# A change to a kernel

A Trainium2 kernel in raw Bass. Each change is traced through the code before it is run; then its result is given, and at the end why.

## The inputs

From the reference program:

~~~python
D_MODEL = 1024
BATCH = 1
SEQ = 512
DEPTH = 2
GRID_W = 64
CTX_LEN = 256
HEAD_DIM = 64
ROPE_THETA = 10000.0
EPS = 1e-6
Q_BLOCK = 128
NEG = -1e30
A_HEADS = 4
A_DQK = 64
A_DV = 2 * A_DQK
B_HEADS = 8
B_KV_HEADS = 2
B_DH = 64
WINDOW = 128
C_HEADS = 8
C_Q_RANK = 256
C_KV_RANK = 128
C_NOPE = 64
C_ROPE = 32
C_DV = 64
D_HEADS = 4
D_DK = 64
D_DV = 128
D_GATE_RANK = 16
D_GATE_TAU = 16.0
D_CHUNK = 64
P_HEADS = 8
P_NKEYS = 128
P_EXPERTS = P_NKEYS * P_NKEYS
P_DKEY = 256
P_TOPK = 16
P_TOK_BLOCK = 128
EVEN_SIZES = (A_HEADS * 2 * A_DQK, A_HEADS * 2 * A_DQK, A_HEADS * A_DV,
              B_HEADS * B_DH, B_KV_HEADS * B_DH, B_KV_HEADS * B_DH)
ODD_SIZES = (C_Q_RANK, C_KV_RANK, C_ROPE,
             D_HEADS * D_DK, D_HEADS * D_DK, D_HEADS * D_DV, D_GATE_RANK, D_GATE_RANK, D_HEADS * D_DV)
EVEN_IN = sum(EVEN_SIZES)
ODD_IN = sum(ODD_SIZES)
kernel_name = "hybrid_diffusion_diffattn_swa_mla_gla_peer"
F32 = jnp.float32
~~~

The reference program's inputs, by name, type and shape:

~~~text
x: float32 [1, 512, 1024]
c: float32 [1, 1024]
ctx: float32 [1, 256, 1024]
c_ctx: float32 [1024]
w_mod: float32 [2, 1024, 6144]
b_mod: float32 [2, 6144]
norm1: float32 [2, 1024]
norm2: float32 [2, 1024]
e_w_in: float32 [1, 1024, 2304]
e_w_out: float32 [1, 1024, 1024]
a_qn: float32 [1, 64]
a_kn: float32 [1, 64]
a_lq1: float32 [1, 64]
a_lk1: float32 [1, 64]
a_lq2: float32 [1, 64]
a_lk2: float32 [1, 64]
a_gn: float32 [1, 128]
b_qn: float32 [1, 64]
b_kn: float32 [1, 64]
b_sink: float32 [1, 8]
o_w_in: float32 [1, 1024, 1984]
o_w_out: float32 [1, 1024, 1024]
c_gq: float32 [1, 256]
c_gkv: float32 [1, 128]
c_wq_up: float32 [1, 256, 768]
c_wkv_up: float32 [1, 128, 1024]
c_qn: float32 [1, 96]
c_kn: float32 [1, 96]
d_wg_f: float32 [1, 16, 256]
d_bg_f: float32 [1, 256]
d_wg_b: float32 [1, 16, 256]
d_bg_b: float32 [1, 256]
d_gn: float32 [1, 128]
p_wq: float32 [2, 1024, 2048]
p_keys: float32 [2, 8, 2, 128, 128]
p_u: float32 [2, 16384, 1024]
p_v: float32 [2, 16384, 1024]
~~~

## The kernel

This version passes the check below. Parts that the changes do not touch are left out, as marked.

~~~python
from contextlib import ExitStack, contextmanager
import numpy as np
import concourse.bass as bass
from concourse import mybir
P = 128
D = 1024
KC = D // P
CTX, SEQ = 256, 512
CT, XT = CTX // P, SEQ // P
NT = CT + XT
TOK = NT * P
BANK = 512
EPS = 1e-6
# ... lines 14 to 16 left out
A_HEADS, A_DQK, A_DV = 4, 64, 128
B_HEADS, B_KV, B_DH = 8, 2, 64
# ... lines 19 to 22 left out
C_HEADS, C_NOPE, C_ROPE, C_DV = 8, 64, 32, 64
C_DQ = C_NOPE + C_ROPE
SOON = 2
G_HEADS, G_DK, G_DV, G_CHUNK, G_RANK, G_TAU = 4, 64, 128, 64, 16, 16.0
CQ, CKV, KPE, DQ, DK, DV, GF, DR = 0, 256, 384, 416, 672, 928, 1440, 1472
ODD_IN = 1984
PH, NK, TOPK = 8, 128, 16
SLOTS = PH * TOPK
# ... lines 31 to 44 left out
def rows(ap, n=P):
    return ap.broadcast_to([n, ap.shape[-1]])
class Memory:
    pass
class Stage:
    def __init__(self, nc, name):
        self.nc, self.name, self.ctx = nc, name, ExitStack()
        self.used = []
# ... lines 53 to 55 left out
        for sem in self.used:
            self.nc.sync.sem_clear(sem)
        return self.ctx.__exit__(*err)
    def sb(self, name, shape, dt=F32):
        return self.ctx.enter_context(self.nc.sbuf_tensor(f"{self.name}_{name}", shape, dt))
    def sem(self, name):
        self.used.append(self.ctx.enter_context(self.nc.semaphore(f"{self.name}_{name}")))
        return self.used[-1]
    def pool_dma_sems(self, m, name, n):
        return [m.ctx.enter_context(self.nc.semaphore(f"{self.name}_{name}{i}")) for i in range(n)]
    def sems(self, name, n):
        return [self.sem(f"{name}{i}") for i in range(n)]
class Table:
    def __init__(self):
        self.items = {}
# ... lines 71 to 74 left out
class Modulation:
    COLS = 4
    def __init__(self, m, a, s, layer, groups, ring, banks):
        self.m, self.a, self.layer, self.groups, self.ring, self.banks = m, a, layer, groups, ring, banks
        self.pieces = KC * len(groups)
        self.w = s.sb("mod_w", [P, ring, self.COLS * BANK])
        self.bias, self.row = s.sb("mod_bias", [P, 2, BANK]), s.sb("mod_row", [P, 2, BANK])
        self.loaded, self.used = s.sems("mod_loaded", ring), s.sem("mod_used")
        self.bias_loaded = s.sems("mod_bias_loaded", 2)
        self.row_ready, self.stored = s.sem("row_ready"), s.pool_dma_sems(m, "mod_stored", 2)
# ... lines 85 to 87 left out
    def load(self, sp, n):
        g, k, q = n // KC, n % KC, n % self.ring
        if n >= self.ring:
            sp.wait_ge(self.used, n - self.ring + 1)
        sp.dma_start(self.w[:, q], self.a["w_mod"][self.layer, self.groups[g], k]).then_inc(self.loaded[q], 16)
        if k == 0:
            if g >= 2:
                sp.wait_ge(self.row_ready, self.COLS * (g - 1))
            for j in range(self.COLS):
                part, cols = self.chunk(g, j)
                sp.dma_start(self.bias[part, g % 2], self.a["b_mod"][self.layer:self.layer + 1, cols].broadcast_to([2, BANK]))\
                    .then_inc(self.bias_loaded[g % 2], 16)
# ... lines 100 to 102 left out
    def tensor(self, pe, n):
        g, k, q = n // KC, n % KC, n % self.ring
        pe.wait_ge(self.loaded[q], 16 * (n // self.ring + 1))
        if k == 0 and g >= len(self.banks):
            pe.wait_ge(self.row_ready, self.COLS * (g - len(self.banks) + 1))
# ... lines 108 to 111 left out
    def vector(self, dve, g):
        dve.wait_ge(self.used, KC * (g + 1))
        dve.wait_ge(self.bias_loaded[g % 2], 16 * self.COLS * (g // 2 + 1))
        if g >= 2:
            dve.wait_ge(self.stored[g % 2], 16 * self.COLS * (g // 2))
        for j in range(self.COLS):
            part, _ = self.chunk(g, j)
            dve.tensor_tensor(self.row[part, g % 2], self.m.ps[part, self.banks[g % len(self.banks)], :], self.bias[part, g % 2], ALU.add)\
                .then_inc(self.row_ready, 1)
    def store(self, queue):
        for g in range(len(self.groups)):
            queue.wait_ge(self.row_ready, self.COLS * (g + 1))
            for j in range(self.COLS):
                part, cols = self.chunk(g, j)
# ... lines 126 to 170 stand in the diff
                dve.reciprocal(den[:, :, :], den[:, :, :])
# ... lines 172 to 179 stand in the diff
                                             op0=ALU.mult, op1=ALU.mult, accum_out=dots[:, n:n + 1])
                dve.tensor_scalar(m.neg_sink[:, :], m.sink[:, :], -1.0, None, ALU.mult)
# ... lines 182 to 260 stand in the diff
def q_of(m, t):
    return m.Qc[:, t, :] if t < CT else m.R[:, t, :]
class InWeights:
    def __init__(self, m, a, s):
        self.m, self.src = m, a["e_w_in"]
        self.w = s.sb("w", [P, 2, 2, KC, BANK // 2])
        self.loaded = s.sems("loaded", 2)
    ORDER = (2, 0, 1, 3, 4)
    def load(self, sp, n):
        for half in range(2):
            c = 2 * self.ORDER[n] + half
            if c < EVEN_IN // 256:
                sp.dma_start(self.w[:, n % 2, half].rearrange("p k n -> p (k n)"), self.src[c]).then_inc(self.loaded[n % 2], 16)
    def prefetch(self, sp):
        for n in range(2):
            self.load(sp, n)
def project_heads(nc, m, a, pre, mods):
# ... lines 278 to 284 left out
    def dst(u):
# ... lines 286 to 292 left out
    with Stage(nc, "ph0") as s:
        sq, ss = s.sb("sq", [P, 2, BANK]), s.sb("ss", [P, 2, 8])
        gains = s.sb("gains", [P, 4, HD])
        cos, sin = s.sb("cos", [P, XT, HD]), s.sb("sin", [P, XT, HD])
        near, far = s.sb("near", [P, 2, 8, HD]), s.sb("far", [P, 2, 8, HD])
        tables_loaded, used = s.sem("tables_loaded"), s.sem("used")
# ... lines 299 to 304 stand in the diff
            return x[:, 0:groups(u) * HD].rearrange("p (g d) -> p g d", d=HD)
        roped = [u for u in range(N_NORM) if units[u][1] >= CT]
        with nc.Block() as block:
            @block.sync
            def _(sp):
                for c in range(4):
                    sp.dma_start(gains[:, c, :], rows(a[gain_of[c]])).then_inc(tables_loaded, 16)
                for tab, name in ((cos, "rope_ab_cos"), (sin, "rope_ab_sin")):
                    sp.dma_start(tab[:, :, :], a[name].rearrange("(t p) d -> p t d", p=P)[:, CT:NT, :]).then_inc(tables_loaded, 16)
                done_loads = 0
                for n in range(2, len(ORDER)):
                    sp.wait_ge(used, n - 1)
                    pre.load(sp, n)
                    while done_loads < mods.pieces and (done_loads < 6 * n - 8 or n == len(ORDER) - 1):
                        mods.load(sp, done_loads)
                        done_loads += 1
            @block.tensor
            def _(pe):
                for u, (n, t) in enumerate(units):
# ... lines 324 to 329 stand in the diff
                        mm = pe.matmul(m.ps[:, u % 4, 0:halves * 256], m.hT[:, k, t * P:(t + 1) * P],
                                       pre.w[:, n % 2, 0:halves, k, :], start=(k == 0), stop=(k == KC - 1))
                    mm.then_inc(done, 1)
                    if t == NT - 1:
                        pe.drain()
                        pe.sem_inc(used, 1)
                    if MOD_AT <= u < MOD_AT + mods.pieces:
                        mods.tensor(pe, u - MOD_AT)
            @block.scalar
            def _(act):
                def square(u):
                    act.wait_ge(done, u + 1)
# ... lines 342 to 349 left out
                def values(u):
                    n, t = units[u]
                    act.wait_ge(done, u + 1)
                    if ORDER[n] == 3:
                        act.copy(dst(u)[:, 2 * HD:BANK], m.ps[:, u % 4, 2 * HD:BANK]).then_inc(copied, 1)
                    else:
                        act.copy(dst(u), m.ps[:, u % 4, 0:256]).then_inc(free[u % 4], 1)
# ... lines 357 to 364 left out
            def _(dve):
                def total(u):
# ... lines 367 to 369 left out
                    dve.tensor_reduce(ss[:, u % 2, 0:groups(u)], heads(sq[:, u % 2], u), AX.X, ALU.add).then_inc(summed, 1)
                def scale(u):
# ... lines 372 to 381 left out
                    if c == 3:
                        dve.wait_ge(copied, u - 3 * NT + 1)
                        dve.sem_inc(free[u % 4], 1)
                    dve.tensor_tensor(x, x, gains[:, c, :].unsqueeze(1).broadcast_to([P, g, HD]), ALU.mult)
                    dve.drain()
                    if u in roped:
                        dve.sem_inc(scaled, 1)
                        f, tab = far[:, u % 2, 0:g, :], sin[:, units[u][1] - CT, :].unsqueeze(1).broadcast_to([P, g, HD])
                        for e in range(2):
                            dve.tensor_tensor(pairs(f, e), pairs(x, 1 - e), pairs(tab, e), ALU.mult)
                def rotate(u):
                    if u in roped:
                        g = groups(u)
# ... lines 395 to 400 stand in the diff
                        total(u)
                    if u:
                        dve.drain()
                        scale(u - 1)
                    if u >= 2:
# ... lines 406 to 411 left out
            def _(pool):
                pool.wait_ge(tables_loaded, 96)
                for i, u in enumerate(roped):
                    g = groups(u)
                    pool.wait_ge(scaled, i + 1)
                    if i >= 2:
                        pool.wait_ge(rotated, i - 1)
                    pool.tensor_tensor(near[:, u % 2, 0:g, :], heads(dst(u), u),
                                       cos[:, units[u][1] - CT, :].unsqueeze(1).broadcast_to([P, g, HD]), ALU.mult)\
                        .then_inc(near_ready, 1)
                mods.store(pool)
class Turns:
    def __init__(self, m, s, bank):
        self.m, self.bank = m, bank
        heads = lambda t: [(m.KV[:, t, KA:KA + 512], 4), (m.KV[:, t, KB:KB + P], 1)] \
            + [(q_of(m, t)[:, c * BANK:(c + 1) * BANK], 4) for c in range(2)]
        self.first = [part for t in range(CT) for part in heads(t)]
        self.rest = [part for t in range(CT, NT) for part in heads(t)]
        self.turned, self.copied = s.sem("part_turned"), s.sems("part_copied", 2)
        self.rest_turned, self.rest_copied = s.sem("rest_turned"), s.sem("rest_copied")
        self.at = {"turn": Table(), "copy": Table()}
        for n in range(len(self.rest)):
            self.at["turn"].put(3 + 6 * n, n)
            self.at["copy"].put(5 + 6 * n, n)
    def turn(self, pe, part, bank):
        x, blocks = part
        for j in range(blocks):
            tr = pe.transpose(self.m.ps[:, bank, j * P:(j + 1) * P], x[:, j * P:(j + 1) * P], self.m.ident[:, :])
        return tr
    def begin_tensor(self, pe):
        for n, part in enumerate(self.first):
            self.turn(pe, part, n).then_inc(self.turned, 1)
        for q in range(2):
            pe.wait_ge(self.copied[q], len(self.first) // 2)
    def begin_copy(self, eng, copy, parity):
        for n in range(parity, len(self.first), 2):
            x, blocks = self.first[n]
            eng.wait_ge(self.turned, n + 1)
            copy(x, self.m.ps[:, n, 0:blocks * P]).then_inc(self.copied[parity], 1)
    def tensor(self, pe, slot):
        for n in self.at["turn"](slot):
            if n:
                pe.wait_ge(self.rest_copied, n)
            self.turn(pe, self.rest[n], self.bank).then_inc(self.rest_turned, 1)
    def scalar(self, act, slot):
        for n in self.at["copy"](slot):
            x, blocks = self.rest[n]
            act.wait_ge(self.rest_turned, n + 1)
            act.copy(x, self.m.ps[:, self.bank, 0:blocks * P]).then_inc(self.rest_copied, 1)
class HeadUnits:
    def __init__(self, m, s, units, begin, probs, probsT, width, s_bank, s_banks, t_bank, o_bank):
        self.m, self.units, self.probs, self.probsT = m, units, probs, probsT
        self.top, self.bias, self.den, self.rec, self.sunk = (
            s.sb(x, [P, 2, 2]) for x in ("top", "bias", "den", "rec", "sunk"))
        self.scored, self.biased, self.exped, self.mixed = (s.sem(x) for x in ("scored", "biased", "exped", "mixed"))
        self.turned, self.copied, self.valued, self.taken = (s.sem(x) for x in ("turned", "copied", "valued", "taken"))
        self.width, self.split, self.splits = width, s.sem("split"), 0
        self.S = m.ps[:, s_bank:s_bank + s_banks, :].rearrange("p b n -> p (b n)").rearrange("p (c n) -> p c n", c=2)
        self.T, self.O = m.ps[:, t_bank, :], m.ps[:, o_bank, 0:P]
        names = ("score", "find", "exp", "mix", "turn", "copy", "value", "take")
        self.at = {name: Table() for name in names}
# ... lines 473 to 515 left out
        both = banks[0] & banks[1]
# ... lines 517 to 519 left out
    def tensor(self, pe, slot):
        m, KV = self.m, self.m.KV
        for r in self.at["value"](slot):
# ... lines 523 to 527 left out
            for x, (c, j) in enumerate(parts):
                vals = slice(VA + i * P, VA + (i + 1) * P) if i < A_HEADS else slice(VB + c * B_DH, VB + (c + 1) * B_DH)
                cols = slice(0, A_DV) if i < A_HEADS else slice(c * B_DH, (c + 1) * B_DH)
# ... lines 531 to 533 left out
        for r in self.at["turn"](slot):
# ... lines 535 to 541 left out
            for x, (c, j) in enumerate(parts):
                tr = pe.transpose(self.T[:, x * P:(x + 1) * P], self.probs[:, c, j * P:(j + 1) * P], m.ident[:, :])
# ... lines 544 to 559 left out
    def vector(self, dve, slot):
# ... lines 561 to 589 left out
        for n in self.at["find"](slot):
# ... lines 591 to 594 left out
            if i >= A_HEADS and t >= CT:
                for j, kt in enumerate(bl):
                    if kt >= CT and kt != t:
                        cols = self.S[:, :, j * P:(j + 1) * P]
# ... lines 599 to 602 left out
            bias = dve.tensor_scalar(self.bias[:, n % 2, :], self.top[:, n % 2, :], -A_DQK ** -0.5, None, ALU.mult)
            if i >= A_HEADS:
                dve.drain()
                j = i - A_HEADS
                bias = dve.tensor_tensor(self.bias[:, n % 2, :], self.bias[:, n % 2, :], m.neg_sink[:, j:j + 5:4], ALU.min)
# ... lines 608 to 634 left out
        mods, turns = Modulation(m, a, s, 1, [0, 1, 2], 8, (0,)), Turns(m, s, 1)
        heads = []
        for t, st in enumerate((s0, s1)):
# ... lines 638 to 643 left out
            def _(sp):
                mods.sync(sp)
            @block.tensor
            def _(pe):
                turns.begin_tensor(pe)
                for slot in range(slots):
                    for n in range(mods.pieces):
                        if steps[n] == slot:
                            mods.tensor(pe, n)
                    turns.tensor(pe, slot)
                    for h in heads:
                        h.tensor(pe, slot)
            @block.vector
            def _(dve):
                turns.begin_copy(dve, dve.tensor_copy, 1)
                for slot in range(slots):
                    for g in range(len(mods.groups)):
                        if steps[KC * g + KC - 1] + 3 == slot:
                            mods.vector(dve, g)
                    for h in heads:
                        h.vector(dve, slot)
                for g in range(len(mods.groups)):
                    if steps[KC * g + KC - 1] + 3 >= slots:
                        mods.vector(dve, g)
            @block.gpsimd
            def _(pool):
                mods.store(pool)
            @block.scalar
            def _(act):
                turns.begin_copy(act, act.copy, 0)
                for slot in range(slots):
                    turns.scalar(act, slot)
                    for h in heads:
                        h.scalar(act, slot)
def joined_front(nc, m, a, h_of, soft, silu, w_low):
    QW, KVW, GW, HN = C_HEADS * C_DQ, C_HEADS * (C_NOPE + C_DV), 2 * G_HEADS * G_DK, C_HEADS
    COLS, CHUNKS = NextFront.COLS, NextFront.CHUNKS
# ... lines 681 to 686 left out
    with Stage(nc, "jf") as s:
# ... lines 688 to 695 left out
        ss = s.sb("ss", [P, 2, 2 * HN])
        near, far = s.sb("near", [P, HN, C_ROPE]), s.sb("far", [P, HN, C_ROPE])
        one, one_ready = s.sb("one", [P, 1]), s.sem("one_ready")
        rows_loaded, w_loaded, unparked_first, unparked_rest = s.sem("rows_loaded"), s.sems("w_loaded", 2), s.sem("unparked_first"), s.sem("unparked_rest")
        rms_ready, h_ready, h_turned, h_copied = (s.sem(x) for x in ("rms_ready", "h_ready", "h_turned", "h_copied"))
        unit_done, unit_taken = s.sem("unit_done"), s.sems("unit_taken", 2)
        cleared, loaded, vec_loaded, ms_cleared, ms_rooted, lat_scaled = (s.sem(x) for x in (
            "cleared", "loaded", "vec_loaded", "ms_cleared", "ms_rooted", "lat_scaled"))
        turned, lat_ready, kv_upped, q_upped, gates_taken = (s.sem(x) for x in (
            "turned", "lat_ready", "kv_upped", "q_upped", "gates_taken"))
# ... lines 706 to 708 left out
        gain, scale_row, shift_row = (fresh_rows[:, n * D:(n + 1) * D] for n in range(3))
# ... lines 710 to 793 left out
                def turn(t):
                    pe.wait_ge(lat_scaled, t + 1)
                    if t:
                        pe.wait_ge(lat_ready, t)
                    cols = [(CKV, P), (GF, 2 * G_RANK)] + ([(CQ, P), (CQ + P, P)] if t >= CT else [])
                    for n, (c, w) in enumerate(cols):
                        tr = pe.transpose(m.ps[0:w, 0, n * P:(n + 1) * P], m.Z[:, t, c:c + w], m.ident[:, :])
                    tr.then_inc(turned, 1)
# ... lines 802 to 1042 left out
        self.top, self.bias, self.den, self.rec = (s.sb(x, [P, 2]) for x in ("top", "bias", "den", "rec"))
        (self.turned, self.copied, self.scored, self.biased, self.exped, self.normed, self.valued, self.taken) = (
            s.sem(x) for x in ("turned", "copied", "scored", "biased", "exped", "normed", "valued", "taken"))
# ... lines 1046 to 1049 left out
        self.T, self.o_bank = m.ps[:, t_bank, :], o_bank
        self.at = {name: Table() for name in ("prepare", "k_copy", "score", "find", "exp", "norm", "turn", "copy", "value", "take")}
# ... lines 1052 to 1143 left out
class LinearUnits:
    KW = G_HEADS * G_DK
    NCH, CCH, XCH = NT * P // G_CHUNK, CT * 2, XT * 2
    SIGMOID, SUMS, SCAN, OUT = 4, 2, 66, 86
    def __init__(self, m, a, s, bank, silu):
        self.m, self.a = m, a
        NCH, KW = self.NCH, self.KW
        self.tri, self.gain = s.sb("tri", [P, 5, P]), s.sb("gain", [P, G_DV])
# ... lines 1152 to 1154 left out
        self.ss, self.junk = s.sb("ss", [P, XT, G_HEADS]), s.sb("junk", [P, G_HEADS, P])
        self.silu = silu
        self.up, self.down, self.stay = (m.Z[:, 2 * n:2 * n + 2, 0:KW] for n in range(3))
        self.bank = bank
# ... lines 1159 to 1163 left out
        self.at = {name: Table() for name in ("silu", "sums", "exps", "scale", "turn", "copy", "kv", "update", "product",
                                              "mask", "output", "out_take", "root", "finish")}
# ... lines 1166 to 1201 left out
    def tensor(self, pe, slot):
        m, KW = self.m, self.KW
        A, B, C, _ = self.banks()
# ... lines 1205 to 1316 left out
        for _ in self.at["finish"](slot):
# ... lines 1318 to 1325 left out
    def scalar(self, act, slot):
        m = self.m
        A, B, C, _ = self.banks()
        both = lambda x: x.rearrange("p (d n) -> p d n", d=2)
# ... lines 1330 to 1356 left out
        for _ in self.at["root"](slot):
# ... lines 1358 to 1366 left out
            def _(sp):
                linear.sync(sp)
            @block.tensor
            def _(pe):
                for slot in range(slots):
                    latent.tensor(pe, slot)
                    linear.tensor(pe, slot)
            @block.vector
            def _(dve):
                for slot in range(slots):
                    latent.vector(dve, slot)
                    linear.vector(dve, slot)
            @block.scalar
            def _(act):
                for slot in range(slots):
                    linear.scalar(act, slot)
                    latent.scalar(act, slot)
# ... lines 1384 to 1438 left out
def first_choice(nc, m, a, layer, tiles, stream, w_out, first, src_of, h_of, grouped=False):
    NH, RING = 2 * PH, 4
    NU = 2 * NH
    HTURN, EXP_AT = 8, 26
    keep = m.n2_scale[layer]
    mods, part_k = m.mods[layer], slice(first // 4, KC // 4)
# ... lines 1445 to 1449 left out
        gate, gain, scale, shift_row = (s.sb(x, [P, D]) for x in ("gate", "gain", "scale", "shift_row"))
        other = s.sb("other", [1, D]) if stream else None
        sq, ss, qT = s.sb("sq", [P, D]), s.sb("ss", [P, 2]), s.sb("qT", [P, 2, P])
        sc, rest = s.sb("sc", [P, NH, NK]), s.sb("rest", [P, 4, NK])
        cand, left = s.sb("cand", [P, 2, TOPK * TOPK]), s.sb("left", [P, 2, TOPK * TOPK])
        posf, shift, total = s.sb("posf", [P, NH, TOPK]), s.sb("shift", [P, PH, TOPK]), s.sb("total", [P, PH])
        part, partf, num = s.sb("part", [P, 2, SLOTS], U32), s.sb("partf", [P, 2, SLOTS]), s.sb("num", [P, 2, SLOTS])
# ... lines 1457 to 1461 left out
        vec_loaded, gate_loaded, kept, o_ready, gn_rooted = (s.sem(x) for x in ("vec_loaded", "gate_loaded", "kept", "o_ready", "gn_rooted"))
        o_turned, o_copied, out_done, out_taken, rooted, h_ready, h_turned, h_copied, scale_ready = (s.sem(x) for x in (
            "o_turned", "o_copied", "out_done", "out_taken", "rooted", "h_ready", "h_turned", "h_copied", "scale_ready"))
# ... lines 1465 to 1471 left out
        with nc.Block(no_gpsimd_drain=True) as block:
# ... lines 1473 to 1491 left out
            def _(pool):
                pool.wait_ge(out_done, 4)
                pool.wait_ge(chosen, 1)
                for slot in range(EARLY):
                    gather(pool, m, a, slot, 0)
                pool.wait_ge(scored, NU)
                for slot in range(EARLY, m.ring.shape[1]):
                    gather(pool, m, a, slot, 0)
            @block.tensor
            def _(pe):
                def turn(n):
                    if grouped:
                        pe.wait_ge(o_ready, n + 1)
                    for k in range(first, KC):
                        tr = pe.transpose(m.ps[:, 2 * n + k // 4, (k % 4) * P:(k % 4 + 1) * P],
                                          src_of(tiles[n])[:, k * P:(k + 1) * P], m.ident[:, :])
                    tr.then_inc(o_turned, 1)
# ... lines 1509 to 1655 left out
class LateScores:
    NH = 2 * PH
    def __init__(self, m, a, s, layer, groups, outs, out_slots, begin, pace, turned_of, q_banks, score_banks, place=None):
        NH = self.NH
        self.place = place
        self.m, self.a, self.layer, self.groups, self.outs = m, a, layer, groups, outs
# ... lines 1662 to 1669 left out
        self.loaded, self.used = s.sems("w_loaded", 3), s.sem("w_used")
        self.q_done, self.qT_ready, self.late_ready = s.sem("q_done"), s.sem("qT_ready"), s.sem("late_ready")
        self.stored = s.sems("late_stored", 2)
        self.at = {name: Table() for name in ("load", "query", "query_copy", "score", "score_copy", "store")}
        self.copied = {}
# ... lines 1675 to 1708 left out
    def load(self, sp, v):
        b, k = self.buffer[v], v % (self.outs + self.NH)
        if v >= 3:
            sp.wait_ge(self.used, v - 2)
        if k < self.outs:
            src = self.a["e_w_out_tiles"][k] if self.layer == 0 else self.a["o_w_out"][0][k * P:(k + 1) * P, :]
            sp.dma_start(self.bufs[b][:, 0:KC * P], src).then_inc(self.loaded[b], 16)
        else:
            sp.dma_start(self.bufs[b], self.a["p_wqk"][self.layer, k - self.outs]).then_inc(self.loaded[b], 16)
# ... lines 1718 to 1745 left out
        for u, k, per in self.at["query"](slot):
# ... lines 1747 to 1793 left out
        self.gain_gn, self.ss, self.rms = m.gain_gn, s.sb("ss", [P, W, A_HEADS]), s.sb("rms", [P, W])
        self.scale, self.shift = s.sb("scale", [P, D]), s.sb("n2_shift", [P, D])
        self.hT = m.hT[:, :, 0:W * P]
# ... lines 1797 to 1800 left out
        self.at = {name: Table() for name in ("gn_root", "gn_scale", "o_turn", "o_copy", "g1_load", "x_load", "n2_load", "out", "out_take",
                                              "n2_square", "n2_scale", "n2_shift", "h_turn", "h_copy")}
# ... lines 1803 to 1839 left out
    def h_of(self, t):
        return self.m.H[:, t % 3, :]
# ... lines 1842 to 1960 left out
class NextFront:
    CHUNKS, COLS = 8, ODD_IN // 8
# ... lines 1963 to 1965 left out
        self.m, self.a, self.mixer, self.added, self.tiles = m, a, mixer, added, tiles
        n, cols = len(tiles), self.COLS
        kv = m.KV[:, :, :].rearrange("p t d -> p (t d)")
        self.hT = kv[:, 0:n * D].rearrange("p (x k c) -> p x k c", k=KC, c=P)
        at = n * D
        self.scale, self.gain, self.shift = (kv[:, at + v * D:at + (v + 1) * D] for v in range(3))
# ... lines 1972 to 1981 left out
        self.loaded, self.stored = s.sems("front_loaded", 2), s.sems("front_stored", 2)
        self.at = {name: Table() for name in ("vec", "square", "scale", "norm", "shift", "turn", "turned", "load", "unit",
                                              "take", "store")}
# ... lines 1985 to 2004 left out
    def load(self, sp, c):
        sp.dma_start(self.w[c % 2], self.a["o_w_in_tiles"][c]).then_inc(self.loaded[c % 2], 16)
# ... lines 2007 to 2040 left out
        for c, x, part in self.at["unit"](slot):
# ... lines 2042 to 2092 left out
    def __init__(self, m, a, s, added, place):
        n = 2 * A_HEADS
        begin = [9 * k for k in range(n)] + [73 + 10 * k for k in range(3 * n)]
        self.mixer = LatentMixer(m, a, s, place, [[0], [1], [2, 3]], begin, [79, 202, 337], [4.4, 4.4, 4.4])
        self.front = NextFront(m, a, self.mixer, added, [0, 1, 2, 3], s)
        self.late = self.mixer.late
# ... lines 2099 to 2114 left out
class LatentPair:
# ... lines 2116 to 2119 left out
        self.top, self.bias, self.den, self.rec, self.rms = (s.sb(x, [P, 2]) for x in ("top", "bias", "den", "rec", "rms"))
# ... lines 2121 to 2127 left out
        self.hT = spare[:, 0:2 * D].rearrange("p (k c) -> p k c", c=2 * P)
        self.junk, self.gate, self.scale = spare[:, 0:D], spare[:, 2 * D:3 * D], spare[:, 3 * D:4 * D]
# ... lines 2130 to 2287 left out
    def scalar(self, act, slot):
# ... lines 2289 to 2300 left out
        for u in self.at["exp"](slot):
# ... lines 2302 to 2305 left out
            act.activation(self.probs[:, u % 2, :], self.S, ACT.Exp, bias=self.bias[:, c], scale=C_DQ ** -0.5,
                           accum_out=self.den[:, c]).then_inc(self.exped, 1)
# ... lines 2308 to 2320 left out
class ChoicePlan:
    def __init__(self, T, ready):
        self.sc_load, self.steps, self.exp = Table(), {}, {}
        for t in range(1, T):
            base, quarters = (t - 1) * SLOTS, 4
            free = base + 2
            for q in range(quarters):
                load = max(base + 2, ready(t, q) + 2)
# ... lines 2329 to 2341 left out
def run_experts(nc, m, a, layer, tiles, last, make_beside, h_of, mixes, take_at):
    T, t0 = len(tiles), tiles[0]
    NH = 2 * PH
    RING = m.ring.shape[1]
    NQ = NH // 4
    with Stage(nc, f"ex{layer}") as s, Stage(nc, f"bs{layer}") as side:
# ... lines 2348 to 2360 left out
        shift = s.sb("shift", [P, PH, TOPK])
        posf = rest[:, 0, :].rearrange("p (h k) -> p h k", k=TOPK)
        partf, num = (rest[:, n, :].rearrange("p (a k) -> p a k", a=2) for n in (1, 2))
        part = rest[:, 3, :].bitcast(U32).rearrange("p (a k) -> p a k", a=2)
# ... lines 2365 to 2382 left out
        with nc.Block() as block:
# ... lines 2384 to 2415 left out
            def _(pool):
                for slot in range(RING, T * SLOTS):
                    t, n = slot // SLOTS, slot % SLOTS
                    if n == 0:
                        pool.wait_ge(chosen, t)
                    pool.wait_ge(spent, slot - RING + 1)
                    pool.sem_inc(claimed, 1)
                    gather(pool, m, a, slot, t)
            @block.vector
            def _(dve):
# ... lines 2426 to 2496 left out
                for slot in range(T * SLOTS):
# ... lines 2498 to 2506 left out
                    dve.scalar_tensor_tensor(out=ring[:, r, 0:D], in0=ring[:, r, 0:D], scalar=1.0,
                                             in1=h_of(t + t0), op0=ALU.mult, op1=ALU.mult,
                                             accum_out=dots[:, t % 2, n:n + 1]).then_inc(dotted, 1)
                take(T - 1)
            @block.scalar
            def _(act):
# ... lines 2513 to 2515 left out
                for slot in range(T * SLOTS):
# ... lines 2517 to 2529 left out
                    act.activation(diag[:, b, :], m.ident[:, :], ACT.Copy, scale=weight[:, b:b + 1]).then_inc(diag_ready, 1)
            @block.tensor
            def _(pe):
                for slot in range(T * SLOTS):
                    t, n, r, b = slot // SLOTS, slot % SLOTS, slot % RING, slot % 4
                    beside.tensor(pe, slot)
                    if n == 0 and t >= mixes:
                        pe.wait_ge(mix_taken, t - mixes + 1)
                    pe.wait_ge(diag_ready, slot + 1)
                    for half in range(2):
                        mm = pe.matmul(mix_banks(t)[:, half, :], diag[:, b, :],
                                       ring[:, r, D + half * BANK:D + (half + 1) * BANK],
                                       start=(n == 0), stop=(n == SLOTS - 1))
                    mm.then_inc(spent, 1)
                    if n == SLOTS - 1:
                        pe.drain()
                        pe.sem_inc(summed, 1)
# ... lines 2547 to 2564 left out
def program(nc, a, out):
    with ExitStack() as ctx:
        m = Memory()
        m.ctx = ctx
        m.mods = nc.dram_tensor("modulations", [2, 2, 6 * D], F32, kind="Internal").ap()
        m.scores = nc.dram_tensor("key_scores", [NT, P, 2 * PH * NK], F32, kind="Internal").ap()
        m.parked = nc.dram_tensor("parked", [NextFront.CHUNKS, P, CT * 2 * NextFront.COLS], F32, kind="Internal").ap()
        m.n2_scale = [nc.dram_tensor(f"norm2_scale{n}", [1, D], F32, kind="Internal").ap() for n in range(2)]
        m.R = ctx.enter_context(nc.sbuf_tensor("R", [P, NT, D], F32))
        m.ident = ctx.enter_context(nc.sbuf_tensor("ident_sb", [P, P], F32))
        m.eps = ctx.enter_context(nc.sbuf_tensor("eps", [P, 1], F32))
        m.csil = ctx.enter_context(nc.sbuf_tensor("csil", [P, KC, 6], F32))
        m.ps = ctx.enter_context(nc.psum_tensor("ps", [P, 8, BANK], F32))
        m.neg_lam = ctx.enter_context(nc.sbuf_tensor("neg_lam", [P, 1], F32))
        m.sink = ctx.enter_context(nc.sbuf_tensor("sink", [P, B_HEADS], F32))
        m.neg_sink = ctx.enter_context(nc.sbuf_tensor("neg_sink", [P, B_HEADS], F32))
        m.band = ctx.enter_context(nc.sbuf_tensor("band_sb", [P, 2, P], F32))
        m.val = ctx.enter_context(nc.sbuf_tensor("val", [P, 2 * PH, TOPK], F32))
        m.pos = ctx.enter_context(nc.sbuf_tensor("pos", [P, 2 * PH, TOPK], U32))
        m.best = ctx.enter_context(nc.sbuf_tensor("best", [P, PH, TOPK], F32))
        m.at = ctx.enter_context(nc.sbuf_tensor("at", [P, PH, TOPK], U32))
        m.expert = ctx.enter_context(nc.sbuf_tensor("expert", [P, 2, SLOTS], U32))
        m.gates = ctx.enter_context(nc.sbuf_tensor("gates", [P, 2, SLOTS], F32))
        m.iota = ctx.enter_context(nc.sbuf_tensor("iota_sb", [P, TOPK], F32))
# ... lines 2589 to 2612 stand in the diff
                first_choice(nc, m, a, 0, CTILES, 1, a["e_w_out"], 0, lambda t: m.Qc[:, t, :], lambda t: m.H[:, t, :], True)
                run_experts(nc, m, a, 0, range(NT), False, lambda s, added, place: BesideFirst(m, a, s, added, place),
                            lambda t: m.H[:, t % 3, :], 1, 2)
        with (nc.sbuf_tensor("H", [P, XT, D], F32) as m.H, nc.sbuf_tensor("V", [P, NT, C_HEADS * C_DV], F32) as m.V,
              nc.sbuf_tensor("K", [P, NT, C_HEADS * C_DQ], F32) as m.K, nc.sbuf_tensor("Qb", [P, 2, C_HEADS * C_DQ], F32) as m.Qb):
            h_of = lambda t: m.H[:, t - CT, :]
            with nc.sbuf_tensor("hT1", [P, KC, 2 * P], F32) as m.hT:
                with nc.sbuf_tensor("Z1", [P, NT, ODD_IN], F32) as m.Z:
                    with (nc.sbuf_tensor("LG", [P, NT, 2 * G_HEADS * G_DK], F32) as m.LG,
                          nc.sbuf_tensor("Qa", [P, SOON, C_HEADS * C_DQ], F32) as m.Qa):
                        with nc.sbuf_tensor("state", [P, 2, 10, 2 * G_DV], F32) as m.state:
# ... lines 2624 to 2631 left out
                with nc.sbuf_tensor("ring1", [P, 8, 2 * D], F32) as m.ring:
                    m.landed = [ctx.enter_context(nc.semaphore(f"landed1_{r}")) for r in range(8)]
                    first_choice(nc, m, a, 1, SOON_TILES, 0, a["o_w_out"][0], C_HEADS * C_DV // P, h_of, h_of)
                    run_experts(nc, m, a, 1, XTILES, True, lambda s, added, place: LatentPair(m, a, s), h_of, 1, 2)
def kernel(**inputs):
# ... lines 2637 to 2640 left out
    inputs = dict(inputs)
    p_u, p_v = inputs.pop("p_u"), inputs.pop("p_v")
    inputs["p_uv"] = np.concatenate([p_u.reshape(-1, D), p_v.reshape(-1, D)], axis=1)
    p_wq, p_keys = inputs.pop("p_wq"), inputs.pop("p_keys")
    L, NH = p_wq.shape[0], 2 * PH
    wq = p_wq.reshape(L, KC, P, NH, P).transpose(0, 3, 2, 1, 4).reshape(L, NH, P, KC * P)
    inputs["p_wqk"] = np.concatenate([wq, p_keys.reshape(L, NH, NK, P).transpose(0, 1, 3, 2)], axis=3)
    pair = np.arange(B_HEADS).reshape(2, B_HEADS // 2).T.reshape(-1)
    b_cols = (pair[:, None] * B_DH + np.arange(B_DH)).reshape(-1)
    order = np.concatenate([np.arange(AQ, AK), BQ + b_cols, np.arange(AK, AV), np.arange(BK, BV), np.arange(AV, BQ),
                            np.arange(BV, EVEN_IN)])
    inputs["e_w_in"] = inputs["e_w_in"][0][:, order].reshape(KC, P, EVEN_IN // 256, 256).transpose(2, 1, 0, 3)\
        .reshape(EVEN_IN // 256, P, KC * 256)
# ... lines 2654 to 2659 stand in the diff
        x = np.ascontiguousarray(x)
        arrays[f"in_{name}"] = x
        a[name] = nc.dram_tensor(f"in_{name}", x.shape, mybir.dt.from_np(x.dtype), kind="ExternalInput").ap()
    out = nc.dram_tensor("out_x", (1, SEQ, D), F32, kind="ExternalOutput").ap()
    program(nc, a, out)
    return run_bass_kernel_spmd(nc, [arrays], core_ids=[0]).results[0]["out_x"]
~~~

## The check

Each version is built for the chip and then run in the instruction-level simulator with its race detector on. The run must end, and the outputs must be finite and agree with the reference within bounds. A version can fail by a data race, a semaphore race, a deadlock, NaN or inf, wrong values, a read of memory that it has not written, or a refusal by the build. The simulator fills memory that was never written with NaN and refuses most reads of bytes that still belong to an earlier tile.

## Change 1, to the kernel above

~~~diff
--- before.py
+++ after.py
@@ -126,45 +126,79 @@
                 queue.dma_start(self.m.mods[self.layer][:, cols], self.row[part, g % 2]).then_inc(self.stored[g % 2], 16)
         for q in range(min(2, len(self.groups))):
             queue.wait_ge(self.stored[q], 16 * self.COLS * ((len(self.groups) - q + 1) // 2))
-def start(nc, m, a):
+def start(nc, m, a, pre, Hn):
+    ROWS, ROW_BANKS = 2 * KC, (6, 7, 0, 1)
     with Stage(nc, "mod") as s:
         craw = s.sb("craw", [P, 2, KC])
         den = s.sb("den", [P, 2, KC])
         c_loaded, exp_done, silu_done = s.sem("c_loaded"), s.sem("exp_done"), s.sem("silu_done")
-        mods = Modulation(m, a, s, 0, [0], KC, (0, 1))
+        mods = Modulation(m, a, s, 0, [0], 4, (0, 1))
         v, junk, dots = s.sb("v", [P, 4, A_DQK]), s.sb("junk", [P, 2, A_DQK]), s.sb("dots", [P, 2])
-        v_loaded, streams_loaded = s.sem("v_loaded"), s.sem("streams_loaded")
-        dots_ready, lam_exp_done = s.sem("dots_ready"), s.sem("lam_exp_done")
+        ss, gain, feature = s.sb("ss", [P, NT]), s.sb("gain", [P, KC]), s.sb("feature", [P, ROWS, 2])
+        v_loaded, streams_loaded, tiles_loaded, gain_loaded = (s.sem(x) for x in ("v_loaded", "streams_loaded", "tiles_loaded", "gain_loaded"))
+        dots_ready, lam_exp_done, eps_ready = s.sem("dots_ready"), s.sem("lam_exp_done"), s.sem("eps_ready")
+        rms_ready, h_ready, turned, copied, rows_turned = (s.sem(x) for x in ("rms_ready", "h_ready", "turned", "copied", "rows_turned"))
         with nc.Block() as block:
             @block.sync
             def _(sp):
                 sp.dma_start(craw[:, 0, :], a["c"].rearrange("o (p k) -> p (o k)", k=KC)).then_inc(c_loaded, 16)
                 sp.dma_start(craw[:, 1, :], a["c_ctx"].rearrange("(p k) -> p k", k=KC)).then_inc(c_loaded, 16)
                 mods.sync(sp)
+                pre.prefetch(sp)
             @block.scalar
             def _(act):
+                act.dma_start(m.R[:, 0:CT, :], a["ctx"].rearrange("b (t p) d -> p (b t) d", p=P)).then_inc(tiles_loaded, 16)
+                act.dma_start(m.R[:, CT:NT, :], a["x"].rearrange("b (t p) d -> p (b t) d", p=P)).then_inc(tiles_loaded, 16)
+                act.dma_start(m.ident[:, :], a["ident"]).then_inc(tiles_loaded, 16)
                 act.wait_ge(c_loaded, 32)
                 act.activation(den[:, :, :], craw[:, :, :], ACT.Exp, scale=-1.0).then_inc(exp_done, 1)
+                act.dma_start(gain[:, :], a["norm1_features"]).then_inc(gain_loaded, 16)
                 for n, key in enumerate(("a_lq1", "a_lk1", "a_lq2", "a_lk2")):
                     act.dma_start(v[:, n, :], rows(a[key])).then_inc(v_loaded, 16)
                 act.dma_start(m.sink[:, :], rows(a["b_sink"])).then_inc(v_loaded, 16)
                 act.dma_start(m.gain_gn[:, :], rows(a["a_gn"])).then_inc(v_loaded, 16)
                 act.dma_start(m.band[:, :, :], a["band"].rearrange("s p k -> p s k")).then_inc(streams_loaded, 16)
-                act.dma_start(m.R[:, 0:CT, :], a["ctx"].rearrange("b (t p) d -> p (b t) d", p=P)).then_inc(streams_loaded, 16)
-                act.dma_start(m.R[:, CT:NT, :], a["x"].rearrange("b (t p) d -> p (b t) d", p=P)).then_inc(streams_loaded, 16)
-                act.dma_start(m.ident[:, :], a["ident"]).then_inc(streams_loaded, 16)
                 act.dma_start(m.iota[:, :], rows(a["iota"])).then_inc(streams_loaded, 16)
+                act.wait_ge(tiles_loaded, 48)
+                act.wait_ge(eps_ready, 1)
+                for t in range(NT):
+                    act.activation(Hn[:, t, :], m.R[:, t, :], ACT.Square, accum_out=ss[:, t:t + 1])
+                    act.drain()
+                act.activation(ss[:, :], ss[:, :], ACT.Sqrt, bias=m.eps[:, :], scale=1.0 / D).then_inc(rms_ready, 1)
+                for t in range(NT):
+                    act.wait_ge(turned, t + 1)
+                    act.copy(m.hT[:, :, t * P:(t + 1) * P],
+                             m.ps[:, 2 + 2 * (t % 2):4 + 2 * (t % 2), :].rearrange("p b (k c) -> p (b k) c", c=P)).then_inc(copied, 1)
                 act.wait_ge(dots_ready, 1)
                 act.activation(dots[:, :], dots[:, :], ACT.Exp).then_inc(lam_exp_done, 1)
-                act.wait_ge(streams_loaded, 80)
+                act.wait_ge(streams_loaded, 32)
             @block.tensor
             def _(pe):
+                def turn(t):
+                    pe.wait_ge(h_ready, t + 1)
+                    if t >= 2:
+                        pe.wait_ge(copied, t - 1)
+                    for k in range(KC):
+                        tr = pe.transpose(m.ps[:, 2 + 2 * (t % 2) + k // 4, (k % 4) * P:(k % 4 + 1) * P],
+                                          Hn[:, t, k * P:(k + 1) * P], m.ident[:, :])
+                    tr.then_inc(turned, 1)
                 pe.wait_ge(silu_done, 1)
                 for n in range(mods.pieces):
                     mods.tensor(pe, n)
+                    if n >= mods.pieces - 4:
+                        turn(n - mods.pieces + 4)
+                for t in range(4, NT):
+                    turn(t)
+                pe.wait_ge(mods.row_ready, mods.COLS)
+                for n in range(ROWS):
+                    part, at = slice(32 * (n // 4), 32 * (n // 4) + 2), n % 4 * P
+                    tr = pe.transpose(m.ps[:, ROW_BANKS[n // 4], n % 4 * 2:n % 4 * 2 + 2], mods.row[part, 0, at:at + P], m.ident[part, part])
+                    if n % 4 == 3:
+                        tr.then_inc(rows_turned, 1)
             @block.vector
             def _(dve):
                 dve.memset(m.csil[:, :, :], 0.0)
+                dve.memset(m.eps[:, :], EPS).then_inc(eps_ready, 1)
                 dve.wait_ge(exp_done, 1)
                 dve.tensor_scalar(den[:, :, :], den[:, :, :], 1.0, None, ALU.add)
                 dve.drain()
@@ -172,8 +206,12 @@
                 dve.drain()
                 dve.tensor_tensor(m.csil[:, :, 2:4].rearrange("p k s -> p s k"), craw[:, :, :], den[:, :, :],
                                   ALU.mult).then_inc(silu_done, 1)
+                dve.wait_ge(rms_ready, 1)
+                dve.reciprocal(ss[:, :], ss[:, :])
+                dve.drain()
+                for t in range(NT):
+                    dve.tensor_scalar(Hn[:, t, :], m.R[:, t, :], ss[:, t:t + 1], None, ALU.mult).then_inc(h_ready, 1)
                 mods.vector(dve, 0)
-                dve.memset(m.eps[:, :], EPS)
                 dve.wait_ge(v_loaded, 96)
                 for n in range(2):
                     dve.scalar_tensor_tensor(out=junk[:, n, :], in0=v[:, 2 * n, :], scalar=1.0, in1=v[:, 2 * n + 1, :],
@@ -182,79 +220,26 @@
                 dve.tensor_scalar(m.gain_gn[:, :], m.gain_gn[:, :], 1.0 - LAM_INIT, None, ALU.mult)
                 dve.drain()
                 dve.sem_inc(dots_ready, 1)
+                for j, bank in enumerate(ROW_BANKS):
+                    dve.wait_ge(rows_turned, j + 1)
+                    dve.tensor_copy(feature[:, 4 * j:4 * j + 4, :], m.ps[:, bank, 0:8].rearrange("p (n s) -> p n s", s=2))
+                dve.drain()
+                dve.wait_ge(gain_loaded, 16)
+                dve.tensor_copy(m.h_shift[:, :, :], feature[:, 0:KC, :])
+                dve.scalar_tensor_tensor(out=m.h_scale[:, :, :], in0=feature[:, KC:ROWS, :], scalar=1.0,
+                                         in1=gain[:, :].unsqueeze(2).broadcast_to([P, KC, 2]), op0=ALU.add, op1=ALU.mult)
+                dve.drain()
+                dve.wait_ge(copied, NT)
+                modulate(dve, m, 1)
                 dve.wait_ge(lam_exp_done, 1)
                 dve.scalar_tensor_tensor(out=m.neg_lam[:, :], in0=dots[:, 1:2], scalar=-LAM_INIT, in1=dots[:, 0:1],
                                          op0=ALU.add, op1=ALU.subtract)
-            @block.gpsimd
-            def _(pool):
-                mods.store(pool)
-class NormVectors:
-    def __init__(self, m, a, s, layer, sub, gain_name, streams):
-        self.m, self.a, self.layer, self.gain_name, self.streams = m, a, layer, gain_name, streams
-        self.shift_at, self.scale_at = 3 * sub * D, (3 * sub + 1) * D
-        self.gain, self.loaded = s.sb("gain", [P, D]), s.sem("vectors_loaded")
-        self.scale = {st: s.sb(f"scale{st}", [P, D]) for st in streams}
-        self.shift = {st: s.sb(f"shift{st}", [P, D]) for st in streams}
-        self.all_loaded = 16 * (1 + 2 * len(streams))
-    def load(self, sp):
-        sp.dma_start(self.gain[:, :], rows(self.a[self.gain_name][self.layer:self.layer + 1, :])).then_inc(self.loaded, 16)
-        for st in self.streams:
-            for dst, at in ((self.scale[st], self.scale_at), (self.shift[st], self.shift_at)):
-                sp.dma_start(dst[:, :], rows(self.m.mods[self.layer, st:st + 1, at:at + D])).then_inc(self.loaded, 16)
-def modulated_norm(nc, m, name, vec, tiles, h_of, prefetch=None, keep=None):
-    with Stage(nc, name) as s:
-        scale, shift = vec.scale, vec.shift
-        ss = s.sb("ss", [P, NT])
-        rms_ready, h_ready = s.sem("rms_ready"), s.sem("h_ready")
-        turned, copied, scaled, kept = s.sem("turned"), s.sem("copied"), s.sem("scaled"), s.sem("kept")
-        with nc.Block() as block:
-            @block.sync
-            def _(sp):
-                if prefetch:
-                    prefetch(sp)
-                if keep is not None:
-                    sp.wait_ge(scaled, 1)
-                    sp.dma_start(keep, scale[0][0:1, :]).then_inc(kept, 16)
-                    sp.wait_ge(kept, 16)
-            @block.scalar
-            def _(act):
-                for t in tiles:
-                    act.activation(h_of(t), m.R[:, t, :], ACT.Square, accum_out=ss[:, t:t + 1])
-                    act.drain()
-                act.activation(ss[:, tiles[0]:tiles[-1] + 1], ss[:, tiles[0]:tiles[-1] + 1], ACT.Sqrt, bias=m.eps[:, :],
-                               scale=1.0 / D).then_inc(rms_ready, 1)
-                for n, t in enumerate(tiles):
-                    act.wait_ge(turned, n + 1)
-                    act.copy(m.hT[:, :, (t - m.h0) * P:(t - m.h0 + 1) * P],
-                             m.ps[:, 2 * (n % 2):2 * (n % 2) + 2, :].rearrange("p b (k c) -> p (b k) c", c=P))\
-                       .then_inc(copied, 1)
-            @block.vector
-            def _(dve):
-                dve.wait_ge(vec.loaded, vec.all_loaded)
-                for st in vec.streams:
-                    dve.scalar_tensor_tensor(out=scale[st][:, :], in0=scale[st][:, :], scalar=1.0,
-                                             in1=vec.gain[:, :], op0=ALU.add, op1=ALU.mult)
-                dve.drain()
-                dve.sem_inc(scaled, 1)
-                dve.wait_ge(rms_ready, 1)
-                dve.reciprocal(ss[:, tiles[0]:tiles[-1] + 1], ss[:, tiles[0]:tiles[-1] + 1])
-                dve.drain()
-                for t in tiles:
-                    st = 1 if t < CT else 0
-                    dve.scalar_tensor_tensor(out=h_of(t), in0=m.R[:, t, :], scalar=ss[:, t:t + 1],
-                                             in1=scale[st][:, :], op0=ALU.mult, op1=ALU.mult)
-                    dve.drain()
-                    dve.tensor_tensor(h_of(t), h_of(t), shift[st][:, :], ALU.add).then_inc(h_ready, 1)
-            @block.tensor
-            def _(pe):
-                for n, t in enumerate(tiles):
-                    pe.wait_ge(h_ready, n + 1)
-                    if n >= 2:
-                        pe.wait_ge(copied, n - 1)
-                    for k in range(KC):
-                        tr = pe.transpose(m.ps[:, 2 * (n % 2) + k // 4, (k % 4) * P:(k % 4 + 1) * P],
-                                          h_of(t)[:, k * P:(k + 1) * P], m.ident[:, :])
-                    tr.then_inc(turned, 1)
+def modulate(dve, m, stream):
+    cols = slice(0, CT * P) if stream else slice(CT * P, TOK)
+    for k in range(KC):
+        done = dve.tensor_scalar(m.hT[:, k, cols], m.hT[:, k, cols], m.h_scale[:, k, stream:stream + 1],
+                                 m.h_shift[:, k, stream:stream + 1], ALU.mult, ALU.add)
+    return done
 Q0, K0, V0 = 0, 1024, 1664
 KA, KB, VA, VB = 0, 512, 640, 1152
 KV_W = 1280
@@ -299,6 +284,7 @@
         done, free = s.sem("done"), s.sems("free", 4)
         squared, summed, rooted = s.sem("squared"), s.sem("summed"), s.sem("rooted")
         scaled, near_ready, rotated, copied = s.sem("scaled"), s.sem("near_ready"), s.sem("rotated"), s.sem("copied")
+        latent_ready = s.sem("latent_ready")
         def pairs(x, which):
             return x.rearrange("p g (f two) -> p g f two", two=2)[:, :, :, which]
         def heads(x, u):
@@ -324,6 +310,8 @@
                     halves = 1 if ORDER[n] == 4 else 2
                     if t == 0:
                         pe.wait_ge(pre.loaded[n % 2], 16 * (2 * (n // 2) + halves))
+                    if u == CT:
+                        pe.wait_ge(latent_ready, 1)
                     if u >= 4:
                         pe.wait_ge(free[u % 4], u // 4)
                     for k in range(KC):
@@ -395,6 +383,7 @@
                         dve.wait_ge(near_ready, roped.index(u) + 1)
                         dve.tensor_tensor(heads(dst(u), u), near[:, u % 2, 0:g, :], far[:, u % 2, 0:g, :], ALU.add)\
                             .then_inc(rotated, 1)
+                modulate(dve, m, 0).then_inc(latent_ready, 1)
                 dve.wait_ge(tables_loaded, 96)
                 for u in range(N_NORM + 1):
                     if u < N_NORM:
@@ -2589,24 +2578,21 @@
         m.gain_gn = ctx.enter_context(nc.sbuf_tensor("gain_gn", [P, A_DV], F32))
         m.out = out
         CTILES, XTILES = range(CT), range(CT, NT)
-        m.h0 = 0
-        start(nc, m, a)
+        m.h_shift, m.h_scale = (ctx.enter_context(nc.sbuf_tensor(x, [P, KC, 2], F32)) for x in ("h_shift", "h_scale"))
         def later_scores(layer):
             both = m.R[:, 0:CT, :] if layer else m.Qc[:, :, :]
             return both.rearrange("p t d -> p (t d)").rearrange("p (h k) -> p h k", k=NK)
+        m.h0 = 0
         m.later_scores = later_scores
         with (nc.sbuf_tensor("KV", [P, NT, KV_W], F32) as m.KV, nc.sbuf_tensor("H0", [P, 3, D], F32) as m.H,
               nc.sbuf_tensor("Qc", [P, CT, D], F32) as m.Qc):
             with nc.sbuf_tensor("hT0", [P, KC, TOK], F32) as m.hT:
-                with nc.sbuf_tensor("Hn", [P, NT, D], F32) as Hn, Stage(nc, "win0") as s:
-                    pre, mods = InWeights(m, a, s), Modulation(m, a, s, 0, [1, 2], 2, (4, 5))
-                    with Stage(nc, "v00") as sv:
-                        vec = NormVectors(m, a, sv, 0, 0, "norm1", (0, 1))
-                        def prefetch(sp):
-                            vec.load(sp)
-                            pre.prefetch(sp)
-                        modulated_norm(nc, m, "n00", vec, range(NT), lambda t: Hn[:, t, :], prefetch)
-                    project_heads(nc, m, a, pre, mods)
+                with Stage(nc, "win0") as s:
+                    pre = InWeights(m, a, s)
+                    with nc.sbuf_tensor("Hn", [P, NT, D], F32) as Hn:
+                        start(nc, m, a, pre, Hn)
+                    with Stage(nc, "win0m") as sm:
+                        project_heads(nc, m, a, pre, Modulation(m, a, sm, 0, [1, 2], 2, (4, 5)))
                 context_attention(nc, m, a)
             with nc.sbuf_tensor("hTc", [P, KC, CT * P], F32) as m.hT, nc.sbuf_tensor("ring0", [P, 8, 2 * D], F32) as m.ring:
                 m.landed = [ctx.enter_context(nc.semaphore(f"landed0_{r}")) for r in range(8)]
@@ -2654,6 +2640,7 @@
     e_w_out = inputs["e_w_out"][0][np.concatenate([np.arange(A_HEADS * A_DV), A_HEADS * A_DV + b_cols])]
     inputs["e_w_out"] = e_w_out
     inputs["e_w_out_tiles"] = e_w_out.reshape(KC, P, KC, P).transpose(2, 1, 0, 3).reshape(KC, P, KC * P)
+    inputs["norm1_features"] = np.asarray(inputs["norm1"])[0].reshape(KC, P).T
     inputs["w_mod"] = inputs["w_mod"].reshape(L, P, KC, 3, 4 * BANK).transpose(0, 3, 2, 1, 4)
     inputs["o_w_in_tiles"] = inputs["o_w_in"][0].reshape(KC, P, 8, ODD_IN // 8).transpose(2, 1, 0, 3).reshape(8, P, KC * (ODD_IN // 8))
     for name, x in (inputs | shape_constants()).items():
~~~

### Trace

1. Inventory, in diff order.
 - `start` gains `pre, Hn`. The modulation ring goes from 8 to 4. New tiles are `ss`, `gain` and `feature`; new semaphores are `tiles_loaded`, `gain_loaded`, `eps_ready`, `rms_ready`, `h_ready`, `turned`, `copied`, `rows_turned`.
 - SP adds `pre.prefetch`. ACT loads `R` and `ident` first, does Square/Sqrt, and copies banks 2–5 into `hT`; `streams_loaded` drops to 32.
 - PE adds `turn(t)` (banks 2–5) and 16 small transposes (banks 6, 7, 0, 1).
 - DVE moves the `eps` memset up, scales `Hn`, builds `h_shift`/`h_scale`, and modulates context columns.
 - `mods.store` in `start`, `NormVectors` and `modulated_norm` go; `modulate` arrives.
 - `project_heads` adds `latent_ready`, a wait at `u == CT` and `modulate(dve, m, 0)`.
 - `program` moves `start` inside the `hT0` scope; `kernel` adds `norm1_features`.

2. Does SBUF still fit with `start` nested deeper? Bytes per partition: the globals, `R` included, come to 32,200 (`h_shift` and `h_scale` are 128 of them). `KV` 30,720, `H0` 12,288, `Qc` 8,192 and `hT0` 24,576 bring 107,976. `pre.w` 32,768 and `Hn` 24,576 bring 165,320. `craw` and `den` add 128, `mod_w` 4·2048·4 = 32,768, bias and row 8,192, `v`, `junk` and `dots` 1,544, the new tiles 24+32+128 = 184. Total: 208,136. The Trainium skill puts the usable size at about 208 KiB, 212,992. The old norm stage held 165,192 + 24,576 (ring-2 modulation) + 20,480 (vectors) + 24 = 210,272, so this peak is lower than one that already built.

3. Can the four-way wait graph close a cycle? PE waits `silu_done`, which needs only `c_loaded`, ACT's Exp and DVE. Pieces 0–3 need ring slots 0–3. Piece 4 needs `loaded[0]` = 32, whose load waits `used` ≥ 1. Then `turn(0)` waits `h_ready` ≥ 1; DVE signals it after `rms_ready`, which ACT gives after 48 on `tiles_loaded` and `eps_ready`. DVE increments `eps_ready` as its second instruction, before its first wait. DVE gives all six `h_ready` before `mods.vector` waits `used` ≥ 8. Reaching piece 7 needs `turn(2)`, which needs `copied` ≥ 1; ACT's copies need only `turned`. The last, `turn(5)`, waits `copied` ≥ 4, which is copy 3. After that ACT waits `dots_ready`, given by DVE before it waits `rows_turned`. No cycle.

4. Counts. `v_loaded` has four vectors plus `sink` and `gain_gn`: 96. `streams_loaded` has band and iota: 32. `tiles_loaded` has three DMAs: 48. Each wait takes the full total, so partial DMA increments cannot satisfy it early.

5. Are `Hn` and `ss` ordered? ACT's Square writes `Hn[:, t]` as scratch, with `act.drain()` after each, then Sqrt in place on `ss` carries `rms_ready`. DVE runs reciprocal, drains, then overwrites `Hn`. PE reads `Hn[:, t]` after `h_ready` ≥ t+1; `ident` is covered through the same chain, since ACT waited 48 beforehand. `eps` is written before the Sqrt by `act.wait_ge(eps_ready, 1)`.

6. PSUM banks. Group 0 of the modulation accumulates in bank 0 alone. `turn` uses 2,3 for even t and 4,5 for odd; PE returns to 2,3 at t=2 only once `copied` ≥ 1. Could the row transposes hit a bank in use? Bank 0 is reused at n = 8, after `pe.wait_ge(mods.row_ready, mods.COLS)` shows DVE's four reads of it done. Bank 1 is idle in `start`. The skill warns that different row tiles must not access the same bank at the same time; row tile j has its own `ROW_BANKS[j]`. Four transposes in one bank hit distinct column pairs and accumulate nothing. DVE reads bank j only after `rows_turned` ≥ j+1, while PE is in a later bank.

7. Legality of the small transposes: input `[2,128]` and `m.ident[part, part]` `[2,2]` both start at partition 32j, one of the permitted 0/32/64/96; output is `[128,2]`, fp32. `chunk` is left out, but the two-row bias load and four chunks per group agree with `slice(32j, 32j+2)`; that remains unprinted.

8. Values. Row chunk n holds features of 128: n 0–7 shift, 8–15 scale. `feature[p, n, s]` is feature 128k+p of stream s, matching `reshape(KC, P).T` for the gain. `craw[:, 0]` is `c`, so s=0 is the latent and s=1 the context, as the old `st = 1 if t < CT`. The transformed `hT` becomes x/rms·(1+scale)·gain + shift, the old formula reassociated. `feature` is drained before use, `gain_loaded` is waited, and `h_scale` is drained before `modulate`. The two pointer scalars are both fp32.

9. Is `modulate(dve, m, 1)` ordered against ACT? `dve.wait_ge(copied, NT)` covers all six copies, including latent columns that the next block's `modulate(dve, m, 0)` edits.

10. Can PE read unmodulated columns in `project_heads`? u = 0, 1 use context tiles, finished in the earlier Block. The term `u - 3 * NT + 1` shows u = n·6 + t, so u = 2 is the first latent tile, and it waits `latent_ready`. Eight DVE instructions run but only the k = 7 one increments. Does that cover k = 0…6? The skill describes VectorE as strict FIFO, with the next op starting after the pipe empties, so the eighth completion follows the earlier writes; the stale-read warning concerns a same-engine reader, whereas here PE reads after a completion increment. This is the thinnest spot, yet supported. DVE does the modulation before any wait, so no deadlock.

11. Removed work. `mods.store` no longer fills columns 0–2047 of `m.mods[0]`; their printed reader, `NormVectors` with sub 0, goes too. Groups 1 and 2 are still stored by `project_heads`. The removed names' only printed use is in the replaced lines. Prefetch lands in `pre.w`, owned by the outer `win0` stage, with its semaphores not cleared by the `mod` exit. `Hn` is released after that Block, before `win0m` reuses the space.

12. Weighing: no certain fault. The riskiest new access is PE's read of latent `hT`, closed by `pe.wait_ge(latent_ready, 1)` with VectorE's in-order completion; next is bank 0's reuse, closed by the `row_ready` wait. The forecast is that the version passes.

Verdict before the run: it passes the check (chance of passing: 82 in 100).

### Result

The version passed the check. It also gave the right result on a Trainium2 chip.

## Why change 1 passed

A near version failed with a data race:

~~~text
PsumBankConflict: PSUM bank conflict (core 0): PE WRITE(ps) and the earlier PE WRITE(ps) both use PSUM bank 6, partitions 0-31, and nothing orders them: the earlier instruction is PE instruction #84 and engine PE is only synchronized with PE instructions through #64. PSUM collision: two Tensor Engine matmuls from different row tiles (stationary operands at SBUF partitions 0 and 32, tiling mode 32x128) write the same PSUM bank quadrant (partitions 0-127 and 0-127) without ordering. The PE array runs different row tiles of one tiling mode concurrently; on trn2 this is NRT error 1004 (PSUM_COLLISION) at 4 or more fp32 columns per matmul and silently wrong sums at 1-2 columns.
[cut]
~~~

From that version to this one:

~~~diff
--- before.py
+++ after.py
@@ -128,5 +128,5 @@
             queue.wait_ge(self.stored[q], 16 * self.COLS * ((len(self.groups) - q + 1) // 2))
 def start(nc, m, a, pre, Hn):
-    ROWS = 2 * KC
+    ROWS, ROW_BANKS = 2 * KC, (6, 7, 0, 1)
     with Stage(nc, "mod") as s:
         craw = s.sb("craw", [P, 2, KC])
@@ -193,6 +193,7 @@
                 for n in range(ROWS):
                     part, at = slice(32 * (n // 4), 32 * (n // 4) + 2), n % 4 * P
-                    tr = pe.transpose(m.ps[:, 6, 2 * n:2 * n + 2], mods.row[part, 0, at:at + P], m.ident[part, part])
-                tr.then_inc(rows_turned, 1)
+                    tr = pe.transpose(m.ps[:, ROW_BANKS[n // 4], n % 4 * 2:n % 4 * 2 + 2], mods.row[part, 0, at:at + P], m.ident[part, part])
+                    if n % 4 == 3:
+                        tr.then_inc(rows_turned, 1)
             @block.vector
             def _(dve):
@@ -220,6 +221,7 @@
                 dve.drain()
                 dve.sem_inc(dots_ready, 1)
-                dve.wait_ge(rows_turned, 1)
-                dve.tensor_copy(feature[:, :, :], m.ps[:, 6, 0:2 * ROWS].rearrange("p (n s) -> p n s", s=2))
+                for j, bank in enumerate(ROW_BANKS):
+                    dve.wait_ge(rows_turned, j + 1)
+                    dve.tensor_copy(feature[:, 4 * j:4 * j + 4, :], m.ps[:, bank, 0:8].rearrange("p (n s) -> p n s", s=2))
                 dve.drain()
                 dve.wait_ge(gain_loaded, 16)
~~~

The tightest place is the group of 16 row transposes added to PE in `start`. Their inputs start at partition `32 * (n // 4)`, so n 0–3, 4–7, 8–11 and 12–15 form row tiles 0, 32, 64 and 96, and each output covers all 128 partitions.

The deciding rule is on the skill page and in the message: TensorE writes from different row tiles of one tiling mode may not reach one PSUM bank quadrant unordered. Queue order on PE does not supply that order.

The near version sent all 16 to `m.ps[:, 6, 2 * n:2 * n + 2]`. The message reports two PE writes to bank 6 from row tiles 0 and 32. It names no source lines; the pair is likely a transpose of n 0–3 and a later one of n 4–7. At two columns it predicts silently wrong sums on trn2.

`ROW_BANKS[n // 4]`, with `(6, 7, 0, 1)`, gives each row tile its own bank. Banks 2–5 belong to `turn`. Bank 0 held the modulation and is reused at n = 8, after `pe.wait_ge(mods.row_ready, mods.COLS)` has counted DVE's four reads. Each fourth transpose increments `rows_turned`, and DVE waits `j + 1` before reading that bank.

The version also gave the right result on a chip. The near version's chip run: not run.

The trace in hindsight. Step 6 decided it: "row tile j has its own `ROW_BANKS[j]`", with the reuse of bank 0 covered by `row_ready`. The space totals 208,136 and 210,272 recount correctly, as do 96, 32 and 48 in step 4.

Step 10 is false in "the next op starting after the pipe empties": the skill adds that a next op which is not held starts earlier. Its conclusion rests on VectorE's strict FIFO and the completion increment of the k = 7 instruction.

Step 7 relied on the left-out `chunk`, step 10 on the left-out `units`, and step 6 on unprinted lines of `Modulation.tensor`. The pass and the chip result settle those doubts for this version.

To carry over. When small PE transposes or matmuls take inputs from different 32-partition row tiles, check that no two row tiles of one tiling mode write the same PSUM bank quadrant without a wait or an explicit drain between them, and that any reused bank was first read out behind a semaphore.
